# A change to a kernel

A Trainium2 kernel in Tile. Each change is traced through the code before it is run; then its result is given, and at the end why.

## The inputs

From the reference program:

~~~python
D_MODEL = 1024
BATCH = 1
SEQ = 256
DEPTH = 2
PLE_DIM = 256
BLOCK_Q = 128
DIFF_HEADS = 4
DIFF_DK = 64
DIFF_DV = 2 * DIFF_DK
RET_HEADS = 4
RET_DK = 64
RET_DV = 128
RET_CHUNK = 128
FOX_HEADS = 16
FOX_DH = D_MODEL // FOX_HEADS
REL_BUCKETS = 32
REL_MAX_DIST = 128
N_GROUPS = 4
EXPERTS_PER_GROUP = 4
N_EXPERTS = N_GROUPS * EXPERTS_PER_GROUP
TOP_K = 2
D_FF_EXPERT = D_MODEL // 2
DEEPNORM_ALPHA = (2 * DEPTH) ** 0.25
DEEPNORM_BETA = (8 * DEPTH) ** -0.25
LN_EPS = 1e-5
ROPE_BASE = 10000.0
A_QK = DIFF_HEADS * 2 * DIFF_DK
A_V = DIFF_HEADS * DIFF_DV
B_QK = RET_HEADS * RET_DK
B_V = RET_HEADS * RET_DV
EVEN_IN = 2 * A_QK + A_V + 2 * B_QK + 2 * B_V
EVEN_OUT = A_V + B_V
ODD_IN = 3 * FOX_HEADS * FOX_DH + FOX_HEADS
kernel_name = "hybrid_diffattn_retnet_fox_groupmoe"
~~~

The reference program's inputs, by name, type and shape:

~~~text
x: float32 [1, 256, 1024]
p: float32 [2, 1, 256, 256]
rel_bias: float32 [32, 4]
router_w: float32 [1024, 16]
even_w_in: float32 [1, 1024, 3072]
even_w_out: float32 [1, 1024, 1024]
even_lambda: float32 [1, 4, 64]
even_diff_norm: float32 [1, 128]
even_ret_norm: float32 [1, 128]
odd_w_in: float32 [1, 1024, 3088]
odd_b_forget: float32 [1, 16]
odd_w_out: float32 [1, 1024, 1024]
ln_mix_g: float32 [2, 1024]
ln_mix_b: float32 [2, 1024]
ln_ffn_g: float32 [2, 1024]
ln_ffn_b: float32 [2, 1024]
moe_w_gate: float32 [2, 16, 1024, 512]
moe_w_up: float32 [2, 16, 1024, 512]
moe_w_down: float32 [2, 16, 512, 1024]
ple_proj: float32 [2, 256, 1024]
ple_gate: float32 [2, 1024, 1024]
~~~

## The kernel

This version passes the check below. Parts that the changes do not touch are left out, as marked.

~~~python
import math
from contextlib import ExitStack
import numpy as np
import concourse.bass as bass
import concourse.tile as tile
from concourse import mybir
from concourse._compat import with_exitstack
F32 = mybir.dt.float32
FR = mybir.dt.float32r
BF = mybir.dt.bfloat16
F16 = mybir.dt.float16
I32 = mybir.dt.int32
U32 = mybir.dt.uint32
AF = mybir.ActivationFunctionType
OP = mybir.AluOpType
AX = mybir.AxisListType
XSLOT = (0, 1, 4), (3, 0, 4)
D = 1024
S = 256
FF = 512
NE = 16
CAP = 64
ALPHA = 4.0 ** 0.25
EPS = 1e-5
UP = 1024.0
LAM_INIT = 0.8 - 0.6 * math.exp(-0.3 * 0)
NEG = -1e30
DEPTH = 2
NBUF = 18
# ... lines 30 to 36 stand in the diff
EARLY = [("pg", DEPTH - 1, 0, 0), ("pg", DEPTH - 1, 0, 1), ("pg", DEPTH - 1, 1, 0)]
def moe_steps(l):
    def down(p, fh=(0, 1)):
        return [("d", l, e, h) for h in fh for e in UNITS[p]]
# ... lines 41 to 49 stand in the diff
    for fh in range(2):
        out += down(LAST, (fh,))
        if l == DEPTH - 1 and fh == 0:
            out += EARLY
    out.append(("pp", l, 1))
    i = out.index(("u", l, 2, 1))
    return out[:i] + out[i + 2:i + 8] + out[i:i + 2] + out[i + 8:]
def plan():
    out = []
    for l in range(DEPTH):
        if l == 0:
            cols = [0, 512, 1536, 1024, 2048, 2560]
            out += [("ein", c, kh) for c in cols for kh in range(2)]
        else:
            def qk(g):
                return [("oqk", g, kh) for kh in range(2)]
            def v(h):
                return [("ov", h, kh) for kh in range(2)]
            out += qk(0) + v(0) + qk(1) + v(1) + qk(2) + qk(3)
        out += [("wo", l, kh, nh) for kh in range(2) for nh in range(2)]
        out += moe_steps(l)
        out += [k for k in [("pg", l, nh, kh) for nh in range(2) for kh in range(2)] if k not in EARLY]
    return out
PLAN = plan()
NCHUNK = len(PLAN)
def stored():
    moe = [(n, l, e, h) for l in range(DEPTH) for e in range(NE) for n in "gud" for h in range(2)]
    return moe + [k for k in PLAN if k not in set(moe)]
STORED = stored()
AT = {k: i for i, k in enumerate(STORED)}
PLACE = {}
for _l in range(DEPTH):
    _i = PLAN.index(("g", _l, 0, 0))
    for _j, _p in PLACES.items():
        if (_l, _j) != (DEPTH - 1, 79):
            PLACE[_i + _j] = _p
def piece(inp, key):
    n = key[0]
    def kn(w, k0, c0, nk=4, nc=512):
        return w[k0 * 128:(k0 + nk) * 128, c0:c0 + nc].reshape(nk, 128, nc).transpose(1, 0, 2)
    if n == "ein":
        a = kn(inp["even_w_in"][0], 4 * key[2], key[1])
    elif n == "oqk":
        w = inp["odd_w_in"][0]
        g, kh = key[1:]
        a = np.concatenate([kn(w, 4 * kh, 256 * g, nc=256), kn(w, 4 * kh, 1024 + 256 * g, nc=256)], axis=2)
    elif n == "ov":
        a = kn(inp["odd_w_in"][0], 4 * key[2], 2048 + 512 * key[1])
    elif n == "wo":
        w = inp["even_w_out"][0] if key[1] == 0 else inp["odd_w_out"][0]
        a = kn(w, 4 * key[2], 512 * key[3])
    elif n in "gu":
        a = kn(inp["moe_w_gate" if n == "g" else "moe_w_up"][key[1], key[2]], 4 * key[3], 0)
    elif n == "d":
        a = kn(inp["moe_w_down"][key[1], key[2]], 2 * key[3], 0, nk=2, nc=1024)
    elif n == "pp":
        a = np.concatenate([kn(inp["ple_proj"][key[1]], 0, 512 * key[2], nk=2)] * 2, axis=1)
    else:
        a = kn(inp["ple_gate"][key[1]], 4 * key[3], 512 * key[2])
# ... lines 109 to 136 left out
    c[:, C_R:C_R + 96] = (r[:, None] % 32) == (np.arange(96)[None] % 32)
    inv = (10000.0 ** (-np.arange(32, dtype=np.float32) / 32)).astype(np.float32)
    ang = np.arange(256, dtype=np.float32)[:, None] * inv[None]
    cos, sin = np.cos(ang), np.sin(ang)
    ct = np.concatenate([cos, cos], 1).reshape(2, 128, 64)
    st = np.concatenate([-sin, sin], 1).reshape(2, 128, 64)
    c[:, C_CT:C_CT + 128] = ct.transpose(1, 0, 2).reshape(128, 128)
    c[:, C_ST:C_ST + 128] = st.transpose(1, 0, 2).reshape(128, 128)
    e = np.zeros((33, 384), np.float32)
    b = t5_buckets()
    for m in range(384):
        dd = 255 - m
        if dd >= 0:
            e[b[dd], m] = 1
        else:
            e[32, m] = NEG
    lg = np.log1p(-np.exp2(-5.0 - np.arange(4, dtype=np.float64)))
    rel = np.arange(256)[None, :] - r[:, None]
    dt = np.where(rel[:, None, :] >= 0, np.exp(np.maximum(rel, 0)[:, None, :] * lg[None, :, None]), 0.0) * 0.125
    return c, e, dt.astype(np.float32).reshape(128, 1024)
P_MG, P_MB, P_FG, P_FB, P_DG, P_RG, P_BF, P_RW, P_WF, P_END = 0, 16, 32, 48, 64, 65, 66, 67, 323, 579
def params(inp):
    p = np.zeros((128, P_END), np.float32)
    def col(a):
        return a.reshape(2, 8, 128).transpose(2, 0, 1).reshape(128, 16)
    p[:, P_MG:P_MG + 16] = col(inp["ln_mix_g"])
    p[:, P_MB:P_MB + 16] = col(inp["ln_mix_b"])
    p[:, P_FG:P_FG + 16] = col(inp["ln_ffn_g"])
    p[:, P_FB:P_FB + 16] = col(inp["ln_ffn_b"])
    p[:, P_DG] = inp["even_diff_norm"][0]
    p[:, P_RG] = inp["even_ret_norm"][0]
    for i in range(3):
        p[32 * i:32 * i + 16, P_BF] = inp["odd_b_forget"][0]
    rw, wf = (p[:, a:a + 256].reshape(128, 8, 32) for a in (P_RW, P_WF))
    rw[:, :, :16] = inp["router_w"].reshape(8, 128, 16).transpose(1, 0, 2)
    wf[:, :, :16] = inp["odd_w_in"][0][:, 3072:].reshape(8, 128, 16).transpose(1, 0, 2)
    return p
@with_exitstack
def trunk(ctx: ExitStack, tc, w, xT_d, pT_d, prm_d, rows_d, rb_d, cst_d, e_d, dt_d, out):
    nc = tc.nc
    PE, ACT, DVE, POOL = nc.tensor, nc.scalar, nc.vector, nc.gpsimd
    const = ctx.enter_context(tc.tile_pool(name="const", bufs=1))
    big = ctx.enter_context(tc.tile_pool(name="big", bufs=1))
    wp = ctx.enter_context(tc.tile_pool(name="wp", bufs=NBUF * CUT))
    wsp = ctx.enter_context(tc.tile_pool(name="wsp", bufs=NSPL))
    small = ctx.enter_context(tc.tile_pool(name="small", bufs=2))
    psum = ctx.enter_context(tc.tile_pool(name="psum", bufs=4, space=bass.MemoryType.PSUM))
    dram = ctx.enter_context(tc.tile_pool(name="dram", bufs=1, space=bass.MemoryType.DRAM))
    def bank(tag, dt=F32):
        return psum.tile([128, 512], dt, name=tag, tag=tag)
    ahead = {}
    pos = [0]
    def room(n=4):
        return [wp.tile([128, 2048 // CUT], F32, name="wt", tag="wt") for _ in range(n * CUT // 4)]
    def quarters(t):
        return [x[:, j:j + 512] for x in t for j in range(0, x.shape[-1], 512)]
    ranked = {}
    def source(key, c):
# ... lines 195 to 200 stand in the diff
        for _ in range(n):
            i = pos[0]
            if i >= NCHUNK:
                return
            place = PLACE.get(i)
            if place == "split":
                t = [wsp.tile([128, 512], F32, name="wt", tag=g) for g in ("whi", "wlo") for _ in range(2)]
            elif place is None:
                t = room(2 if PLAN[i][0] == "pp" else 4)
            elif place == "late":
                t = [late[0].tile([128, 2048], F32, name="wt", tag="late")]
            else:
                t = [slot(XSLOT[PLAN[i][1]][place], "wt", shape=(128, 2048))]
            c = 0
            for part in t:
                n = part.shape[-1]
                m = 512 if PLAN[i][0] == "d" and PLAN[i][2] in UNITS[LAST] and PLAN[i][3] else n
                for j in range(0, n, m):
                    nc.sync.dma_start(out=part[:, j:j + m], in_=source(PLAN[i], slice(c + j, c + j + m)))
                c += n
            t = quarters(t)
            ahead[PLAN[i]] = t
            pos[0] += 1
    def take(key, drop=True):
        while key not in ahead:
            fetch()
        return ahead.pop(key) if drop else ahead[key]
    late = [None]
    stay = const.tile([128, C_END - C_STAY], F32, name="stay")
    prm = const.tile([128, P_END], F32, name="prm")
    def slot(i, name, dt=F32, shape=(128, 8, S)):
        return big.tile(list(shape), dt, name=name, tag=f"s{i}")
    tmp = slot(2, "tmp", shape=(128, 2048))
    lam_p = tmp[:, 1024:1280]
    em = tmp[0:33, 1280:1664]
    bt = tmp[0:4, 1664:2048]
    cst = tmp[:, 1280:2048]
    rb = const.tile([33, 4], F32, name="rb")
    scr = dram.tile([4, 384], F32, name="scr")
    sap = scr[:, :]
    brev = tmp[:, 0:1024].rearrange("p (h k) -> p h k", h=4)
    x0 = slot(4, "x0")
    for i in range(2):
        ahead[PLAN[i]] = quarters(room())
    pos[0] = 2
    for k in range(8):
        if k < 2 or k % 2 == 0:
            k2 = slice(k, k + (2 if k else 1) - k % 2)
            nc.sync.dma_start(out=x0[:, k2, :], in_=xT_d[:, k2, :])
        c = (k % 4) * 512
        nc.sync.dma_start(out=ahead[PLAN[k // 4]][k % 4], in_=w[AT[PLAN[k // 4]], :, c:c + 512])
    nc.sync.dma_start(out=rb, in_=rb_d)
    nc.sync.dma_start(out=em, in_=e_d)
    mhalf = const.tile([128, 8], F32, name="mhalf")
    DVE.memset(mhalf, -0.5)
    warm = const.tile([128, 1], F32, name="warm")
    def preload(after=None):
        with tc.issue_after(after.ins) if after else ExitStack():
# ... lines 259 to 270 left out
    def centred(l):
# ... lines 272 to 274 left out
        for i, p in enumerate((P_MG, P_MB)):
            DVE.tensor_tensor(gb[:, :, 16 * i:16 * i + 16], rw[:, :, 0:16],
                              prm[:, p + 8 * l:p + 8 * l + 8][:, :, None].to_broadcast([128, 8, 16]), op=OP.mult)
        DVE.tensor_reduce(sums, gb.rearrange("p k e -> p e k"), axis=AX.X, op=OP.add)
        o = bank("w")
        PE.matmul(o[:, 0:32], lhsT=ones, rhs=sums, start=True, stop=True)
        DVE.tensor_copy(rc, o[:, 16:32])
        DVE.scalar_tensor_tensor(rw[:, :, 16:32], o[:, None, 0:16].to_broadcast([128, 8, 16]), -1.0 / D,
# ... lines 283 to 285 left out
    def split(hi, lo, src, after=None, eng=None, first=None):
# ... lines 287 to 291 left out
    def part(key, j, *how):
        if (key, j) not in parted:
            if held and not how:
                how = held.pop(0)
            parted[key, j] = wsplit(take(key, drop=j == 3)[j], *how)
        return parted[key, j]
# ... lines 298 to 300 left out
    def early(keys, after):
        for key in keys:
            for j in range(4):
                t = wp.tile([128, 2048 // CUT], FR, name="wf", tag="wt")
                hi, lo = t[:, 0:512], t[:, 512:1024]
                after = split(hi, lo, take(key, drop=j == 3)[j], after[1], None, after[0])
                parted[key, j] = hi, lo
# ... lines 308 to 337 left out
    def layer_norm_T(acc, dst, g0, b0, two, n2=None, residual=None, parts=None, copies=None, parting=None):
        st = [small.tile([128, 2, 6], F32, name="lnst") for _ in range(2)]
        pw = []
        m2 = small.tile([128, 2, 2], F32, name="lnmv", bufs=1)
        v2, r2, nm = [small.tile([128, 2], F32, name=n, bufs=1) for n in ("lnve", "lnrs", "lnnm")]
        def bn(tt, nh):
            DVE.bn_stats(st[tt][:, nh, :], acc[tt][nh])
        def stats(tt):
# ... lines 346 to 348 left out
            i = DVE.tensor_scalar(v2[:, tt], m2[:, tt, 1], EPS / ALPHA ** 2, 1.0 if parts else UP ** -2, op0=OP.add,
# ... lines 350 to 358 left out
        def own(tt):
            return [two.tile([128, 512], F32, name="tok", tag=("a", "aT", "sT", "sT")[2 * tt + nh], bufs=1 + tt)
# ... lines 361 to 366 left out
        def transposed(src, j):
            pt = bank("w").rearrange("p (b t) -> p b t", b=4)
# ... lines 369 to 381 left out
        def turn_parts(tok):
            at = [(0, 0), (1, 0), (1, 1), (2, 0), (2, 1), (3, 0), (3, 1), (4, 0)]
            pts = [bank("w" if i < 4 else "acc").rearrange("p (b t) -> p b t", b=2) for i in range(5)]
# ... lines 385 to 435 left out
        z = [two.tile([128, 512], F32, name="tok", tag="sT") for _ in range(2)]
# ... lines 437 to 451 left out
        lt, _ = logits_T(rw, [dst], ((0, 128), (128, 256)))
# ... lines 453 to 475 left out
    def logits_T(w32, xs, tiles=((0, S),)):
        o = bank("w")
# ... lines 478 to 486 left out
    def even(x2, y2, acc):
        with ExitStack() as es:
            one = es.enter_context(tc.tile_pool(name="ev1", bufs=1))
            two = es.enter_context(tc.tile_pool(name="ev2", bufs=2))
# ... lines 491 to 493 left out
            def heads_T(dst, c0, scale):
                keys = [("ein", c0, kh) for kh in range(2)]
                bk = [bank("acc") for _ in range(2)]
# ... lines 497 to 501 left out
            pb = bank("w")
# ... lines 503 to 519 left out
            def a_scores(h):
                t = two.tile([128, 2, 384], F32, name="t")
                sb = [bank("w") for _ in range(2)]
# ... lines 523 to 538 left out
                ri = two.tile([128, 2, 2], F32, name="ri", bufs=4)
# ... lines 540 to 546 left out
                pt = bank("w")
# ... lines 548 to 553 left out
            def tok(c0, then={}):
                keys = [("ein", c0, kh) for kh in range(2)]
                bk = [bank("acc") for _ in range(2)]
# ... lines 557 to 573 left out
            for i in range(2):
                o = bank("w")
# ... lines 576 to 582 left out
            for tt in range(2):
# ... lines 584 to 586 left out
                DVE.tensor_tensor(rot[:, tt, :].rearrange("p (h d) -> p h d", d=64), q3,
                                  ctb[:, None, :].to_broadcast([128, 8, 64]), op=OP.mult)
                sw = rot[:, 2 + tt, :].rearrange("p (h d) -> p h d", d=64)
                for i in range(2):
                    DVE.tensor_tensor(sw[:, :, 32 * i:32 * i + 32], q3[:, :, 32 - 32 * i:64 - 32 * i],
                                      stb[:, None, 32 * i:32 * i + 32].to_broadcast([128, 8, 32]), op=OP.mult)
# ... lines 593 to 599 left out
            for i in range(2):
                pt = bank("w").rearrange("p (b t) -> p b t", b=2)
# ... lines 602 to 607 left out
            vb_sb, sg = vg[:, 0:2, :], vg[:, 2:4, :]
# ... lines 609 to 614 left out
            for b in range(2):
                sb = [bank("w") for _ in range(2)]
# ... lines 617 to 633 left out
            DVE.tensor_scalar(gs[:, 0:1], prm[:, P_DG:P_DG + 1], (1.0 - LAM_INIT) / ALPHA, None, op0=OP.mult)
            DVE.tensor_scalar(gs[:, 1:2], prm[:, P_RG:P_RG + 1], 1.0 / ALPHA, None, op0=OP.mult)
            def to_yT(src, k0, g, tt):
                pt = bank("w").rearrange("p (b t) -> p b t", b=4)
# ... lines 638 to 644 left out
            def a_val(tt):
                o = bank("w")
# ... lines 647 to 662 left out
                DVE.tensor_tensor(y.rearrange("p (h d) -> p h d", h=4), o.rearrange("p (h d) -> p h d", h=4),
                                  sc[:, :, None].to_broadcast([128, 4, 128]), op=OP.mult)
                return y
            yb = []
            def b_val(tt):
                o = bank("w")
# ... lines 669 to 691 left out
            for tt in range(2):
                ACT.activation(sg[:, tt, :], gb[tt], AF.Silu)
            x = whole(x2, (POOL, 0, 2), (POOL, 2, 4), (POOL, 4, 6), (POOL, 6, 8))
            for tt in range(2):
                DVE.tensor_tensor(yb[tt], yb[tt], sg[:, tt, :], op=OP.mult)
# ... lines 697 to 708 left out
    def out_proj(l, x, y2, acc, kh, nh, k0=0, k1=4):
        if not acc:
            for tt in range(2):
                acc.append([bank("acc") for _ in range(2)])
# ... lines 713 to 725 left out
    def odd(x2, x, y2, acc):
        with ExitStack() as es:
            one = es.enter_context(tc.tile_pool(name="od1", bufs=1))
            two = es.enter_context(tc.tile_pool(name="od2", bufs=2))
# ... lines 730 to 736 left out
            def forget():
                pz = bank("w")
                PE.matmul(pz[0:96, 0:256], lhsT=sumr, rhs=zt.pop(), start=True, stop=True)
                bf = prm[0:96, P_BF:P_BF + 1]
                az, mz = [two.tile([128, 384], F32, name="z", tag="p", bufs=4)[0:96, 0:256] for _ in range(2)]
# ... lines 742 to 748 left out
                part = two.tile([128, 384], BF, name="z", tag="p", bufs=4)[0:96, 0:256]
# ... lines 750 to 759 left out
            def values(vh):
                keys = [("ov", vh, kh) for kh in range(2)]
                bk = [bank("acc") for _ in range(2)]
# ... lines 763 to 766 left out
            def qk_proj(g, then={}):
                keys = [("oqk", g, kh) for kh in range(2)]
                bk = [bank("acc") for _ in range(2)]
# ... lines 770 to 775 left out
            def scores(g, b, q, k):
                sb = [bank("w") for _ in range(2)]
# ... lines 778 to 783 left out
                for i in range(2):
                    h = 4 * g + 2 * b + i
                    s = sb[i]
                    PE.matmul(s[:, 0:256], lhsT=sel[:, h:h + 1].to_broadcast([96, 128]), rhs=cum3, start=False, stop=True,
                              skip_group_check=True)
                    PE.matmul(s[:, 256:384], lhsT=sel[:, h:h + 1].to_broadcast([96, 128]), rhs=cum3[:, 0:128], start=False, stop=True,
                              skip_group_check=True)
                    nm = two.tile([128, 2], F32, name="nm", bufs=4)
                    p = two.tile([128, 384], F32, name="p", bufs=4)
# ... lines 793 to 795 left out
                    rs = two.tile([128, 2], F32, name="rs", bufs=4)
# ... lines 797 to 799 left out
                    ri = two.tile([128, 2], F32, name="ri", bufs=4)
# ... lines 801 to 805 left out
            def turn(ps):
                for i in range(2):
                    pt = bank("w")
# ... lines 809 to 816 left out
            def values_T(g, b, pT):
                o = bank("w")
# ... lines 819 to 826 left out
                ACT.activation(yh[:, blk, :], o[:, 0:256], AF.Copy, scale=1.0 / ALPHA)
                DVE.scalar_tensor_tensor(yl[:, blk, :], o[:, 0:256], 1.0 / ALPHA, yh[:, blk, :],
# ... lines 829 to 874 left out
    def router(l, lt, rstd, finish, keep, residual, two):
        lb = bank("w")
        lg = lb[:, 0:32].rearrange("p (t e) -> p t e", t=2)
        for tt in range(2):
            lm = PE.matmul(lg[:, tt, :], lhsT=lt[:, tt * 128:(tt + 1) * 128], rhs=sumr[:, 16 * tt:16 * tt + 16], start=True, stop=True)
        def new(shape, name, dt=F32):
            return small.tile([128] + shape, dt, name=name, bufs=1)
        lq = new([16], "r_lq")
        DVE.scalar_tensor_tensor(lq, lg[:, 1, :], rstd, rc, op0=OP.mult, op1=OP.add)
        nm = new([2], "r_nm")
        ex = new([2, 16], "r_e")
        rs = new([2], "r_rs")
        for tt, t in ((0, lg[:, 0, :]), (1, lq)):
            DVE.tensor_reduce(nm[:, tt:tt + 1], t, axis=AX.X, op=OP.max, negate=True)
            i = ACT.activation(ex[:, tt, :], t, AF.Exp, bias=nm[:, tt:tt + 1], accum_out=rs[:, tt:tt + 1])
        with tc.issue_after(lm.ins):
            residual(3, 8)
        rest = finish(i)
        residual(8, 12)
        e4 = ex.rearrange("p t (g a) -> p (t g) a", g=4)
        sm = new([8, 6], "r_sm")
        DVE.tensor_tensor(sm[:, :, 0:2], e4[:, :, 0:2], e4[:, :, 2:4], op=OP.add)
        DVE.tensor_tensor(sm[:, :, 2:4], e4[:, :, 0:4:2], e4[:, :, 1:4:2], op=OP.add)
        DVE.tensor_tensor(sm[:, :, 4:5], e4[:, :, 0:1], e4[:, :, 3:4], op=OP.add)
        DVE.tensor_tensor(sm[:, :, 5:6], e4[:, :, 1:2], e4[:, :, 2:3], op=OP.add)
        gs = new([2, 4], "r_gs")
        DVE.tensor_reduce(gs.rearrange("p t g -> p (t g)"), sm, axis=AX.X, op=OP.max)
        gm, g2 = new([2], "r_gm"), new([2], "r_g2")
        c4, o1 = new([2, 4], "r_c4"), new([2, 4], "r_o1")
        DVE.tensor_reduce(gm, gs, axis=AX.X, op=OP.max)
        for tt in range(2):
            DVE.scalar_tensor_tensor(c4[:, tt, :], gs[:, tt, :], gm[:, tt:tt + 1], w4, op0=OP.is_equal, op1=OP.mult)
        DVE.tensor_reduce(g2, c4, axis=AX.X, op=OP.max)
        DVE.tensor_tensor(o1, c4, g2[:, :, None].to_broadcast([128, 2, 4]), op=OP.subtract)
        pm = new([8, 4], "r_pm")
        DVE.scalar_tensor_tensor(pm, o1.rearrange("p t g -> p (t g)")[:, :, None].to_broadcast([128, 8, 4]), 2.0, e4,
                                 op0=OP.mult, op1=OP.add)
        pm2 = pm.rearrange("p (t g) a -> p t (g a)", t=2)
        m8, x8 = new([2, 8], "r_m8"), new([2, 8], "r_x8", U32)
        for tt in range(2):
            DVE.max(out=m8[:, tt, :], in_=pm2[:, tt, :])
        for tt in range(2):
            DVE.max_index(out=x8[:, tt, :], in_max=m8[:, tt, :], in_values=pm2[:, tt, :])
        eq = new([2, 2, 16], "r_eq")
        for tt in range(2):
            DVE.tensor_tensor(eq[:, tt], i16[:, None, :].to_broadcast([128, 2, 16]),
                              x8[:, tt, 0:2, None].to_broadcast([128, 2, 16]), op=OP.is_equal)
        M = keep.tile([128, 2, 16], BF, name="r_M")
        DVE.tensor_tensor(M, eq[:, :, 0, :], eq[:, :, 1, :], op=OP.add)
        pp = bank("w")
        pv = pp[:, 0:32].rearrange("p (t e) -> p t e", t=2)
        PE.matmul(pv[:, 0, :], lhsT=strictb, rhs=M[:, 0, :], start=True, stop=True)
        PE.matmul(pv[:, 1, :], lhsT=onesb, rhs=M[:, 0, :], start=True, stop=False)
        pm = PE.matmul(pv[:, 1, :], lhsT=strictb, rhs=M[:, 1, :], start=False, stop=True)
        with tc.issue_after(pm.ins):
            residual(12, 16)
        pos = keep.tile([128, 2, 16], F32, name="r_pos")
        DVE.scalar_tensor_tensor(pos, pv, 1.0, M, op0=OP.add, op1=OP.mult)
        cnt = pp[:, 32:48]
        for tt in range(2):
            PE.matmul(cnt, lhsT=onesb, rhs=M[:, tt, :], start=tt == 0, stop=tt == 1)
# ... lines 936 to 946 stand in the diff
                              in_[:, :, None, FIXED:].to_broadcast([128, 2, NS, NS]), op=OP.mult)
            DVE.tensor_reduce(out[:, :, FIXED:], prod, axis=AX.X, op=OP.add)
        def order(behind):
            with tc.issue_after(behind):
                DVE.tensor_copy(load, cnt)
                DVE.scalar_tensor_tensor(key[:, 0, 0:NS], load[:, FIXED:], 16.0, i16[:, 0:NS], op0=OP.mult, op1=OP.subtract)
# ... lines 953 to 964 stand in the diff
            DVE.reciprocal(ri, rs)
            pr = new([2, 2], "r_pr")
            DVE.tensor_tensor(pr, m8[:, :, 0:2], ri[:, :, None].to_broadcast([128, 2, 2]), op=OP.mult)
            gsum = new([2], "r_gsum")
            DVE.tensor_tensor(gsum, pr[:, :, 0], pr[:, :, 1], op=OP.add)
            DVE.reciprocal(gsum, gsum)
            DVE.tensor_tensor(pr, pr, gsum[:, :, None].to_broadcast([128, 2, 2]), op=OP.mult)
            e2 = eq.rearrange("p t j e -> p (t j) e")
            DVE.tensor_tensor(e2, e2, pr.rearrange("p t j -> p (t j)")[:, :, None].to_broadcast([128, 4, 16]), op=OP.mult)
            gate = keep.tile([128, 2, 16], F32, name="r_gate")
            DVE.tensor_tensor(gate, eq[:, :, 0, :], eq[:, :, 1, :], op=OP.add)
# ... lines 976 to 982 stand in the diff
            fm = small.tile([1, 16], F32, name="r_fm")
# ... lines 984 to 994 stand in the diff
            def gather(q):
                sl[q] = two.tile([128, 2, 8 * CAP], F16, name="sel", tag="a" if q else "aT", bufs=1)[:, :, 0:4 * CAP]
                xg[q] = slot(xs, "xg")
                return select(q, sl[q])
            def together(q):
                us = UNITS[2 * q:2 * q + 2]
                return [us[0] + us[1]] if len(us) == 2 and us[1] == (us[0][-1] + 1, us[0][-1] + 2) else us
            def select(q, sel):
                c = 0
                for es in together(q):
                    n, p = len(es), pos if q == 0 else spos
                    s = LIGHT if es in UNITS and n == 4 else CAP
                    for tt in range(2):
                        i = DVE.tensor_tensor(sel[:, tt, c:c + n * s].rearrange("p (e s) -> p e s", e=n),
                                              slots[:, None, 0:s].to_broadcast([128, n, s]),
                                              p[:, tt, es[0]:es[0] + n, None].to_broadcast([128, n, s]), op=OP.is_equal)
                    c += n * s
                return i
            def rows(q, kbs):
                xt, sel = xg[q], sl[q]
                n = 128 * len(UNITS[2 * q:2 * q + 2])
                os = {kb: bank("w").rearrange("p (b s) -> p b s", b=2)[:, :, 0:n] for kb in kbs}
                for tj in ((0, 1, 2), (3,)):
                    for kb, b, i in [(kb, b, i) for kb in kbs for b in range(2) for i in tj]:
                        tt, j, k = i // 2, i % 2, 2 * kb + b
                        PE.matmul(os[kb][:, b, :], lhsT=n2[j][:, tt, k * 128:(k + 1) * 128], rhs=sel[:, tt, 0:n],
                                  start=b == 0 and i == 0, stop=i == 3, skip_group_check=True)
                for kb in kbs:
                    o = os[kb]
                    for b in range(2):
                        k = 2 * kb + b
                        g, be = prm[:, g0 + k:g0 + k + 1], prm[:, b0 + k:b0 + k + 1]
                        if kb % 2:
                            DVE.tensor_scalar(xt[:, k, 0:n], o[:, b, :], g, be, op0=OP.mult, op1=OP.add)
# ... lines 1029 to 1048 stand in the diff
                sT[q] = st
                gg = two.tile([128, 2], F32, name="gg")
# ... lines 1051 to 1063 stand in the diff
                for n in ("g", "u"):
                    if n == "u" and between:
                        between()
                    ps[n] = o = bank("w")
                    ws = {}
                    for kh in range(2):
                        for i, e in enumerate(UNITS[p]):
                            ws[i, kh] = take((n, l, e, kh))
                    for k in range(8):
                        if n == "g" and k == 4 and amid:
                            amid()
                        for i in range(len(UNITS[p])):
                            m = 128 // len(UNITS[p])
                            c = (p % 2) * 128 + m * i
                            PE.matmul(o[m * i:m * i + m, :], lhsT=xg[p // 2][:, k, c:c + m],
                                      rhs=ws[i, k // 4][k % 4], start=k == 0, stop=k == 7)
                return ps
            def act(ps):
                a = two.tile([128, FF], F32, name="a", bufs=1)
                ACT.activation(a, ps["g"], AF.Silu)
                DVE.tensor_tensor(a, a, ps["u"], op=OP.mult)
                return a
            def act_T(p, a):
                pt = bank("w")
                for f in range(4):
                    PE.transpose(pt[:, f * 128:(f + 1) * 128], a[:, f * 128:(f + 1) * 128], ident)
                t = two.tile([128, 4, 128], F32, name="aT", bufs=1)
                DVE.tensor_copy(t.rearrange("p f s -> p (f s)"), pt)
                aT[p] = t
            def down(p):
                ws = {}
                for fh in range(2):
                    for i, e in enumerate(UNITS[p]):
                        ws[i, fh] = take(("d", l, e, fh))
                ob = [bank("w") for _ in range(2)]
                steps = [(f, nh, i) for f in range(4) for nh in range(2) for i in range(len(UNITS[p]))]
                m = 128 // len(UNITS[p])
                if p == LAST:
                    steps.sort(key=lambda s: (s[0] // 2, s[2]))
                for f, nh, i in steps:
                            PE.matmul(ob[nh][m * i:m * i + m, :], lhsT=aT[p][:, f, m * i:m * i + m],
                                      rhs=ws[i, f // 2][2 * (f % 2) + nh],
                                      start=f == 0, stop=f == 3)
                y2 = []
                gg = gsl[p // 2][:, p % 2:p % 2 + 1]
                for nh in range(2):
                    yh, yl = [wsp.tile([128, 512], FR, name=n, tag=n) for n in ("whi", "wlo")]
                    with ExitStack() as es:
                        if last:
                            for i in last:
                                es.enter_context(tc.issue_after(i.ins))
                        last[:] = (ACT.activation(yh, ob[nh], AF.Copy, scale=gg),
                                   DVE.scalar_tensor_tensor(yl, ob[nh], gg, yh, op0=OP.mult, op1=OP.subtract))
                    y2.append((yh, yl))
                return y2
            def scatter(p, y2):
                for nh in range(2):
                    for tt in range(2):
                        for i in range(2):
                            j = PE.matmul(acc[tt][nh], lhsT=sT[p // 2][:, p % 2, tt * 128:(tt + 1) * 128],
                                          rhs=y2[nh][i], start=False,
                                          stop=p == LAST and i == 1, skip_group_check=True)
# ... lines 1126 to 1134 stand in the diff
                for j in range(4):
                    o = bank("w").rearrange("p (b t) -> p b t", b=2)
                    hT.append(wsp.tile([128, 2, S], F32, name="ohT", tag="wlo"))
                    for b in range(2):
                        k = 2 * j + b
                        for tt in range(2):
                            for i in range(2):
                                PE.matmul(o[:, b, tt * 128:(tt + 1) * 128], lhsT=n2[i][:, tt, k * 128:(k + 1) * 128],
                                          rhs=id16, start=i == 0, stop=i == 1, skip_group_check=True)
                        ACT.activation(hT[j][:, b, :], o[:, b, :], AF.Identity, bias=prm[:, b0 + k:b0 + k + 1],
                                       scale=prm[:, g0 + k:g0 + k + 1])
                pieces = w[0:DEPTH * NE * 6].rearrange("(x j) p (k c) -> x j p k c", j=6, k=4)
                downs = w.rearrange("x p (r c) -> x p r c", r=4)
                with tc.For_i(0, 4 * NE) as it:
                    e, f = [nc.s_assert_within(v, 0, m, skip_runtime_bounds_check_because="of 64 steps, four to an expert")
                            for v, m in ((it >> 2, NE - 1), (it & 3, 3))]
                    gu = {}
                    for j in range(4):
                        gu[j] = wsp.tile([128, 4, 128], F32, name="ow", tag="whi")
                        nc.gpsimd.dma_start(out=gu[j], in_=pieces[bass.ds(e + l * NE, 1), j, :, :, bass.ds(f * 128, 128)])
                    oe = T([128, 2], F32, name="oe", tag="oe", bufs=1)
                    DVE.tensor_copy(oe, og[:, :, bass.ds(e, 1)])
                    ob = bank("w")
                    for tt in range(2):
                        PE.matmul(ob[:, tt * 128:(tt + 1) * 128], lhsT=oe[:, tt:tt + 1].to_broadcast([128, 128]), rhs=ident,
                                  start=tt == 0, stop=True, skip_group_check=True)
                    o = bank("w")
                    for i in range(2):
                        for k in range(8):
                            PE.matmul(o[:, i * S:(i + 1) * S], lhsT=gu[2 * i + k // 4][:, k % 4, :], rhs=hT[k // 2][:, k % 2, :],
                                      start=i == 0 and k == 0, stop=k == 7, skip_group_check=True)
                    at = T([128, S], F32, name="oa", tag="a", bufs=1)
                    ACT.activation(at, o[:, 0:S], AF.Silu)
                    DVE.tensor_tensor(at, at, o[:, S:2 * S], op=OP.mult)
                    DVE.tensor_tensor(at, at, ob[:, 0:S], op=OP.mult)
                    for nh in range(2):
                        wt = wsp.tile([128, 512], F32, name="ow", tag="whi")
                        nc.gpsimd.dma_start(out=wt, in_=downs[bass.ds((e + l * NE) * 6 + 4 + nc.s_assert_within(f >> 1, 0, 1, skip_runtime_bounds_check_because="of four"), 1), :, bass.ds(nc.s_assert_within((f & 1) * 2 + nh, 0, 3, skip_runtime_bounds_check_because="of four"), 1), :])
                        for tt in range(2):
                            PE.matmul(acc[tt][nh], lhsT=at[:, tt * 128:(tt + 1) * 128], rhs=wt, start=False, stop=False,
                                      skip_group_check=True)
            def pp(half, pT, ppT):
                wpp = take(("pp", l, half))
                out = []
                if l == DEPTH - 1:
                    for tt in range(2):
                        pb = bank("w")
                        for k in range(2):
                            PE.matmul(pb, lhsT=pT[:, k, tt * 128:(tt + 1) * 128], rhs=wpp[k], start=k == 0, stop=k == 1)
                        out.append((ppT.rearrange("p (t h q) s -> p t h (q s)", t=2, h=2)[:, tt, half, :], pb))
                    return out
                for kb in (2 * half, 2 * half + 1):
                    pb = bank("w").rearrange("p (b t) -> p b t", b=2)
                    for b in range(2):
                        for k in range(2):
                            c = (2 * kb + b) % 4 * 128
                            PE.matmul(pb[:, b, :], lhsT=wpp[k][:, c:c + 128], rhs=pT[:, k, :],
                                      start=k == 0, stop=k == 1, skip_group_check=True)
                    out.append((ppT[:, 2 * kb:2 * kb + 2, :], pb))
                return out
            def broadcast():
                gb = slot(XSLOT[l][0], "gb", shape=(128, 2, 2, 512))
                for j, p in enumerate((P_FG, P_FB)):
                    for nh in range(2):
                        o = bank("w")
                        for b in range(4):
                            c = p + 8 * l + 4 * nh + b
                            PE.transpose(o[:, b * 128:(b + 1) * 128], prm[:, c:c + 1].to_broadcast([128, 128]), ident)
# ... lines 1203 to 1209 left out
            for p in range(len(UNITS)):
# ... lines 1211 to 1214 left out
                if p:
                    y2 = down(p - 1)
# ... lines 1217 to 1224 left out
                if p == 4:
                    fetch(11)
                    rv = nc.values_load(fi, min_val=0, max_val=1)
# ... lines 1228 to 1233 left out
                if p == PPAT:
                    pT = slot(XSLOT[l][1], "pT", shape=(128, 2, S))
                    nc.gpsimd.dma_start(out=pT, in_=pT_d[l])
                    ppT = keep.tile([128, 8, S], F32, name="ppT", tag="late")
                    for o in pp(0, pT, ppT):
                        DVE.tensor_scalar(*o, 0.5, None, op0=OP.mult)
            with tc.issue_after(scatter(LAST, down(LAST)).ins):
                return ppT, pp(1, pT, ppT), gb
    def ple(l, h2T, h22, ppT):
        x2 = slot(3, "xh", FR), slot(0, "xl", FR)
        x0 = Blocks(room())
        def gates(nh):
            keys = [("pg", l, nh, kh) for kh in range(2)]
            gb = [bank("acc") for _ in range(2)]
# ... lines 1248 to 1256 left out
        for nh, key in ((0, ("pg", l, 1, 0)), (1, ("oqk", 0, 0))):
            gb = gates(nh)
            prepare([key])
# ... lines 1260 to 1262 left out
    def ple_out(l, toks, after, h22, pp, gb):
        fetch(4)
        h, xs = [[t for _ in range(2) for t in room(2)] for _ in range(2)]
# ... lines 1266 to 1276 left out
        def mix(g, tt, nh, c, eng=DVE):
# ... lines 1278 to 1284 left out
        for nh in range(2):
            keys = [("pg", l, nh, kh) for kh in range(2)]
            gs = [bank("w" if i > 1 else "acc")[:, 0:u[1].stop - u[1].start] for i, u in enumerate(units[nh])]
# ... lines 1288 to 1304 left out
    for l in range(DEPTH):
        acc, y2 = [], []
        (even if l == 0 else odd)(*((x2,) if l == 0 else (x2, x0)), y2, acc)
        with ExitStack() as es:
            keep = es.enter_context(tc.tile_pool(name=f"mk{l}", bufs=1))
            two = es.enter_context(tc.tile_pool(name=f"mo{l}", bufs=2))
            late[0] = keep
# ... lines 1312 to 1316 left out
            def residual(i0, i1):
                for i in range(i0, i1):
                    tt, k = i // 8, i % 8
                    if len(z2) == tt:
                        z2.append([bank("acc") for _ in range(2)])
# ... lines 1322 to 1326 left out
            ppT, copies, gb = moe(l, hT, n2, acc, keep, two, hs, residual, *lgt)
# ... lines 1328 to 1335 left out
def kernel(**inputs):
# ... lines 1337 to 1340 left out
    arrays = {
        "in_w_dram": np.stack([piece(inp, k) for k in STORED]),
        "in_xT_dram": inp["x"][0].T.reshape(8, 128, S).transpose(1, 0, 2),
# ... lines 1344 to 1359 left out
~~~

## The check

Each version is built for the chip and then run in the instruction-level simulator with its race detector on. The run must end, and the outputs must be finite and agree with the reference within bounds. A version can fail by a data race, a semaphore race, a deadlock, NaN or inf, wrong values, a read of memory that it has not written, or a refusal by the build. The simulator fills memory that was never written with NaN and refuses most reads of bytes that still belong to an earlier tile. Tile gives a tile its slot at its first write; tiles of one tag take their slots in the order in which the code first writes them, while other ready work may be reordered; a deadlock over slots is found when the kernel is built.

## Change 1, to the kernel above

~~~diff
--- before.py
+++ after.py
@@ -30,7 +30,7 @@
 CUT = 2
 NSPL = 4
 PPAT = 5
-FIXED, LIGHT = 4, 32
+FIXED, LIGHT = 6, 32
 UNITS = [(0, 1), (2, 3), (4, 5), (6, 7), (8, 9), (12, 13, 14, 15), (10, 11)]
 LAST = len(UNITS) - 1
 PLACES = {20: "split", 21: "split", **{j + i: n for j in (14, 37, 58) for i, n in enumerate((0, 1, "late"))}, 79: 0, 22: 2}
@@ -41,9 +41,7 @@
     out = []
     for p in range(len(UNITS)):
         out += [(n, l, e, kh) for n in ("g", "u") for kh in range(2) for e in UNITS[p]]
-        if p == 1:
-            out += down(0) + down(1)
-        elif p > 2:
+        if p:
             out += down(p - 1)
         if p == PPAT:
             out.append(("pp", l, 0))
@@ -195,6 +193,8 @@
         if key[0] in ("g", "u", "d") and key[2] >= FIXED:
             l = key[1]
             of = w[(l * NE + FIXED) * 6:(l + 1) * NE * 6].rearrange("(x j) p c -> x j p c", j=6)
+            if callable(ranked[l]):
+                ranked[l] = ranked[l]()
             return of[bass.ds(ranked[l][key[2] - FIXED], 1), "gud".index(key[0]) * 2 + key[3], :, c]
         return w[AT[key], :, c]
     def fetch(n=1):
@@ -936,11 +936,11 @@
         NS = NE - FIXED
         tmp = two.tile([128, 512], F32, name="r_tmp", tag="a", bufs=1)
         key = tmp[:, 0:32].rearrange("p (i e) -> p i e", i=2)
-        perm = tmp[:, 32:176].rearrange("p (r e) -> p r e", r=NS)
-        prod = tmp[:, 176:464].rearrange("p (t r e) -> p t r e", t=2, r=NS)
+        perm = tmp[:, 32:32 + NS * NS].rearrange("p (r e) -> p r e", r=NS)
+        prod = tmp[:, 176:176 + 2 * NS * NS].rearrange("p (t r e) -> p t r e", t=2, r=NS)
         load = tmp[:, 464:480]
         far = tmp[:, 480:496].rearrange("p (i r) -> p i r", i=2)
-        rank = tmp[:, 496:512].bitcast(U32).rearrange("p (i r) -> p i r", i=2)
+        rank = keep.tile([128, 16], U32, name="r_rank")
         spos = keep.tile([128, 2, 16], F32, name="r_spos")
         def arranged(out, in_):
             DVE.tensor_tensor(prod, perm[:, None].to_broadcast([128, 2, NS, NS]),
@@ -953,12 +953,13 @@
             DVE.tensor_scalar(key[:, 1, 0:NS], key[:, 0, 0:NS], -1.0, None, op0=OP.mult)
             for i in range(2):
                 DVE.max(out=far[:, i, :], in_=key[:, i, 0:NS])
-                DVE.max_index(out=rank[:, i, :], in_max=far[:, i, :], in_values=key[:, i, 0:NS])
-            _, ranked[l] = nc.values_load_multi_w_load_instructions(
-                rank[0:1].rearrange("p i r -> p (i r)")[:, 0:NS], engines=[mybir.EngineType.SP], min_val=0, max_val=NS - 1,
-                skip_runtime_bounds_check_because="indices of the largest of so many")
+                DVE.max_index(out=rank[:, i * (NS - 4):i * (NS - 4) + 8], in_max=far[:, i, :], in_values=key[:, i, 0:NS])
+            ranked[l] = lambda: nc.values_load_multi_w_load_instructions(
+                rank[0:1, 0:NS], engines=[mybir.EngineType.SP], min_val=0, max_val=NS - 1,
+                skip_runtime_bounds_check_because="indices of the largest of so many")[1]
             DVE.tensor_tensor(perm, i16[:, None, 0:NS].to_broadcast([128, NS, NS]),
-                              rank.rearrange("p i r -> p (i r)")[:, 0:NS, None].to_broadcast([128, NS, NS]), op=OP.is_equal)
+                              rank[:, 0:NS, None].to_broadcast([128, NS, NS]), op=OP.is_equal)
+            DVE.tensor_copy(spos[:, :, 0:FIXED], pos[:, :, 0:FIXED])
             arranged(spos, pos)
         def later():
             ri = new([2], "r_ri")
@@ -976,7 +977,7 @@
             sgate = keep.tile([128, 2, 16], F32, name="r_sgate")
             DVE.tensor_copy(sgate[:, :, 0:FIXED], gate[:, :, 0:FIXED])
             arranged(sgate, gate)
-            cap = keep.tile([128, 16], F32, name="r_cap")
+            cap = tmp[:, 496:512]
             DVE.memset(cap, float(CAP))
             DVE.tensor_scalar(cap[:, FIXED:], key[:, 1, 0:NS], far[:, 1, 3:4], None, op0=OP.is_ge)
             DVE.tensor_scalar(cap[:, FIXED:], cap[:, FIXED:], float(LIGHT - CAP), float(CAP), op0=OP.mult, op1=OP.add)
@@ -984,11 +985,14 @@
             DVE.tensor_tensor(fm, load[0:1], cap[0:1], op=OP.is_gt)
             fi = keep.tile([1, 1], I32, name="r_fi")
             DVE.tensor_reduce(fi, fm, axis=AX.X, op=OP.max)
-            return gate, sgate, cap, fi
+            beyond = prod.rearrange("p t r e -> p (t r e)")[:, 0:32].rearrange("p (t e) -> p t e", t=2)
+            DVE.tensor_tensor(beyond, pos, cap[:, None, :].to_broadcast([128, 2, 16]), op=OP.is_gt)
+            DVE.scalar_tensor_tensor(gate, beyond, 1.0 / ALPHA, gate, op0=OP.mult, op1=OP.mult)
+            return gate, sgate, fi
         return pos, spos, order, later, rest
     def moe(l, hT, n2, acc, keep, two, xs, residual, *lt):
             pos, spos, order, later, rest = router(l, *lt, keep, residual, two)
-            gate = sgate = cap = fi = None
+            og = sgate = fi = None
             g0, b0 = P_MG + 8 * l, P_MB + 8 * l
             xg, sl, aT, sT, gsl = {}, {}, {}, {}, {}
             last = []
@@ -1029,20 +1033,20 @@
                         else:
                             ACT.activation(xt[:, k, 0:n], o[:, b, :], AF.Identity, bias=be, scale=g)
             def back(q, after=None):
-                nonlocal gate, sgate, cap, fi
+                nonlocal og, sgate, fi
                 if q == 0:
                     with tc.issue_after(after):
-                        gate, sgate, cap, fi = later()
+                        og, sgate, fi = later()
                 s32 = two.tile([128, 2, 4 * CAP], F32, name="sel", tag="a", bufs=1)
                 select(q, s32)
                 o = bank("w").rearrange("p (b t) -> p b t", b=2)
-                og = bank("w")
+                sg = bank("w")
                 us = UNITS[2 * q:2 * q + 2]
                 for b in range(len(us)):
                     for tt in range(2):
                         c = slice(b * 128, (b + 1) * 128)
                         PE.transpose(o[:, b, tt * 128:(tt + 1) * 128], s32[:, tt, c], ident)
-                        PE.matmul(og[:, 16 * b:16 * b + 16], lhsT=s32[:, tt, c], rhs=sgate[:, tt, :],
+                        PE.matmul(sg[:, 16 * b:16 * b + 16], lhsT=s32[:, tt, c], rhs=sgate[:, tt, :],
                                   start=tt == 0, stop=tt == 1, skip_group_check=True)
                 st = two.tile([128, 2, 256], FR, name="sT")
                 DVE.tensor_copy(st[:, 0:len(us)], o[:, 0:len(us)])
@@ -1051,13 +1055,13 @@
                 if len(together(q)) < len(us):
                     for i in range(2):
                         r, c = slice(64 * i, 64 * i + 64), us[0][i]
-                        DVE.tensor_scalar(gg[r], og[r, c:c + 19:18], 1.0 / ALPHA, None, op0=OP.mult)
+                        DVE.tensor_scalar(gg[r], sg[r, c:c + 19:18], 1.0 / ALPHA, None, op0=OP.mult)
                 else:
                     for b, es in enumerate(us):
                         n = 128 // len(es)
                         for i, e in enumerate(es):
                             r = slice(n * i, n * i + n)
-                            DVE.tensor_scalar(gg[r, b:b + 1], og[r, 16 * b + e:16 * b + e + 1], 1.0 / ALPHA, None, op0=OP.mult)
+                            DVE.tensor_scalar(gg[r, b:b + 1], sg[r, 16 * b + e:16 * b + e + 1], 1.0 / ALPHA, None, op0=OP.mult)
                 gsl[q] = gg
             def gate_up(p, between, amid=None):
                 ps = {}
@@ -1126,9 +1130,6 @@
                 return j
             def overflow():
                 T = two.tile
-                og = T([128, 2, 16], F32, name="og", tag="og", bufs=1)
-                DVE.tensor_tensor(og, pos, cap[:, None, :].to_broadcast([128, 2, 16]), op=OP.is_gt)
-                DVE.scalar_tensor_tensor(og, og, 1.0 / ALPHA, gate, op0=OP.mult, op1=OP.mult)
                 id16 = T([128, 128], F16, name="id16", tag="id16", bufs=1)
                 DVE.tensor_copy(id16, ident)
                 hT = []
~~~

### Trace

**Step 1. Hunks.**
- `FIXED` 4→6, so `NS = NE - FIXED` goes 12→10.
- `moe_steps`: the down chunks of unit 1 move behind unit 2's gate and up chunks. `PLACES` stays, so places may land on other chunks.
- `source`: `ranked[l]` may be a callable, run at the first ranked chunk.
- Router: `perm` and `prod` are sized by `NS`; `rank` moves from `tmp[:, 496:512]` to a `keep` tile.
- `order`: `max_index` writes at offset `i * (NS - 4)`; the register load is deferred; `spos[:, :, 0:FIXED]` is copied.
- `later`: `cap` goes into `tmp[:, 496:512]`; `beyond` is new in `prod`; `gate` is overwritten and returned as `og`.
- `back`: the bank `og` becomes `sg`.
- `overflow`: its own `og` computation goes.

**Step 2. Is the rank list a permutation?** `NS - 4 = 6`. Trip i=0 writes the indices of the eight largest keys to columns 0:8. Trip i=1 writes the indices of the eight smallest, smallest first, to columns 6:14. Columns 0..5 then hold the six largest. Columns 6..9 hold the four smallest, once trip 1 has overwritten 6 and 7. The key is `load*16 - i16`, loads being integers, so keys are distinct as far as `i16` counts 0..15; its definition is left out. Six plus four are ten different experts. The two writes overlap, so their order matters: both are VectorE writes to one tile, and Tile tracks write after write. Columns 14 and 15 are never written, but the readers take `rank[0:1, 0:NS]` and `rank[:, 0:NS, None]`, columns 0..9. Each `max` has ten inputs for eight outputs. Column 6 starts at byte 24, a multiple of 4, which meets the start-alignment rule of the Trainium skill's SBUF page.

**Step 3. Do units fit these ranks?** Unit (12,13,14,15) maps to ranks 6..9, the four lightest. `far[:, 1, 3:4]` is the fourth largest negated key, so `is_ge` marks those same four for `LIGHT`. Units (6,7), (8,9), (10,11) map to ranks 0,1, 2,3 and 4,5. Experts 4 and 5 are now fixed.

**Step 4. Who writes the columns of experts 4 and 5 in `spos`?** `select` takes `spos` for q=1, whose units are (4,5) and (6,7). `arranged` writes only `out[:, :, FIXED:]`, columns 6..15. The added `tensor_copy` writes 0..5, so all 16 are written before use. `sgate` has its own copy of 0:FIXED. `together(1)` still joins (4,5) with (6,7), giving `es[0]=4, n=4`: columns 4..7 of `spos`, two fixed and two ranked.

**Step 5. The scratch tile.** `key` 0:32, `perm` 32:132, `prod` 176:376, `load` 464:480, `far` 480:496, `cap` 496:512. Nothing overlaps. `beyond` takes 176:208 inside `prod`, after `arranged(sgate, gate)` has read `prod`; both are VectorE work on one tracked tile. Does `tmp` live too long in tag "a", `bufs=1`? The passing `later` already reads `key`, `far` and `load` from it, the last being `fm`. The new reads follow directly in the same function, before `back` writes `s32` in that tag. No later tile in "a" falls between old and new last reads.

**Step 6. Does overwriting `gate` spoil a reader?** `arranged(sgate, gate)` and the copy to `sgate` precede it in the code, so they see the unscaled values. The new value is `(pos > cap) / ALPHA * gate`, the same product the removed lines made. `pos`, `cap` and `gate` all use the original expert numbers, and the loop reads `og[:, :, bass.ds(e, 1)]` by original number. `nonlocal og` binds in `back`, while `overflow` no longer assigns it and reads the outer name. `sg` replaces every printed bank use. Whether lines 1211 to 1233 name `cap` or `gate` is not visible. All new operands are SBUF tiles on VectorE.

**Step 7. The plan by number.** Before the final swap, old positions 16.. were d0 16–19, d1 20–23, gu2 24–31, gu3 32–39. New are d0 16–19, gu2 20–27, d1 28–31, gu3 32–39. The swap moves positions 14 and 15, `u(2,1)` and `u(3,1)`, behind the next six. The new list is:
- 14–17: d0.
- 18, 19: `g(4,0)`, `g(5,0)`.
- 20, 21: `u(2,1)`, `u(3,1)`.
- 22, 23: `g(4,1)`, `g(5,1)`.
- 24–27: u of 4 and 5.
- 28–31: d1.

From 32 on nothing shifts, so places 37–39, 58–60 and 79 hold the same chunks. Places 14–16 and the "split" at 20, 21 also keep theirs. Only place 22 changes, from `d(2,fh1)` to `g(4,1)`. All are 2048 columns wide, so the shapes suit.

**Step 8. Can slots deadlock?** Consumption is gu1, d0, gu2, d1, gu3, by `gate_up(p)` followed by `down(p - 1)`. The new plan follows this more closely than the old, where d1 was loaded before gu2 but read after it. `wt` has 36 tiles, two a chunk, room for 18 chunks. At p=1, `take(u(2,1))` fetches through 20; d0 and two gate chunks wait meanwhile, well within that. Place 22 uses slot s4. Its reader is now `gate_up(2)` instead of `down(1)`, so the slot is released earlier. Could `xg[1]` share s4 and wait on it? `xs` is set in left-out lines. Were it s4, the old plan would already have had `xg[1]`, which `gate_up(2)` reads, and `d(2,fh1)`, which `down(1)` reads, in one slot, and likely could not have been built. So `xs` is likely another slot.

**Step 9. The deferred load.** The first key with expert 6 or more sits at position 32. In the old plan the first ranked expert, 4, sat at 24. Fetches at given positions therefore need `ranked[l]` later than before, and any fetch that found it set still does. The callable runs while the `in_` argument of `dma_start` is built, so the loads precede that DMA in the code. It returns element `[1]`, the list that `_, ranked[l]` used to unpack, and is replaced by its result, so it runs once per layer. `rank` stays in `keep` until the layer's `ExitStack` closes, and its read happens by `gate_up(3)`. That is before the printed `if p == 4` reads `fi` for the conditional, so the load cannot first appear inside that block. Tile orders it after the VectorE writes. The wait on SP cannot close a cycle through the chunks behind it: `rank` comes from the router, which needs none of experts 6 and up.

**Step 10. Addresses and space.** `of` starts at `(l*16 + 6)*6` and spans ten experts; indices 0..9 stay inside, and `max_val` is 9. `keep` gains 64 bytes for `rank` and loses 64 for `cap`; `two` loses `og`.

**Step 11. Weighing.** No fault was found in the printed lines. The riskiest new access is the deferred SP read of `rank`. It is closed by the `keep.tile` that outlives it and by position 32 lying behind the old first ranked position. Next is `spos` for experts 4 and 5, closed by the added copy. The remaining doubt rests on left-out lines around the fetches and the conditional. The forecast is a pass.

Verdict before the run: it passes the check (chance of passing: 88 in 100).

### Result

The version passed the check. It also gave the right result on a Trainium2 chip.

## Why change 1 passed

A near version read memory that it had not written, or went out of bounds:

~~~text
RuntimeError: Attempt to read data for sbuf tensor r_spos_1489 (id: 266) accessed memory that's potentially conflicting with
  - dt_125 (line 491, id: 22)
~~~

From that version to this one:

~~~diff
--- before.py
+++ after.py
@@ -960,4 +960,5 @@
             DVE.tensor_tensor(perm, i16[:, None, 0:NS].to_broadcast([128, NS, NS]),
                               rank[:, 0:NS, None].to_broadcast([128, NS, NS]), op=OP.is_equal)
+            DVE.tensor_copy(spos[:, :, 0:FIXED], pos[:, :, 0:FIXED])
             arranged(spos, pos)
         def later():
~~~

Raising `FIXED` from 4 to 6 turns experts 4 and 5 into unranked ones. `select(1, ...)` still uses `spos` for units (4, 5) and (6, 7): `together(1)` joins them, so it reads columns 4..7. `arranged(spos, pos)` writes only `out[:, :, FIXED:]`, columns 6..15. With `FIXED` at 4 that left columns 0..3 unwritten, and no printed reader of `spos` touched those, since q = 0 takes `pos`.

The added `DVE.tensor_copy(spos[:, :, 0:FIXED], pos[:, :, 0:FIXED])` fills columns 0..5, so all four columns are written first. It is also the right value: the fixed experts keep their own numbers, as `sgate` does by its own copy.

The near version differs by this line alone. Its message, a read of `r_spos_1489` "potentially conflicting with" `dt_125`, fits bytes of columns 4 and 5 that still belonged to the earlier tile. The message does not name the reading instruction; it is likely the `is_equal` in `select`.

The deciding rule, that the simulator refuses most reads of bytes still belonging to an earlier tile, comes from the check's description and the message. The other moves hold on the printed lines: columns 0..9 of `rank` form a permutation, provided that `i16`, whose definition is left out, counts 0..15, and `gate` is overwritten after its last printed unscaled use.

The trace in hindsight. Step 4 decided it: columns 4..7 are read, `arranged` writes 6..15, and the copy adds 0..5; the near run confirms it. Steps 8 and 9 partly rested on left-out lines: the order of `gate_up` and `down`, the slot behind `xs` (inferred from an assumed refusal by the build), and what the router needs. The pass settles that this build has no slot deadlock, and that no left-out line needing the removed `cap` broke it. The ranking in step 11 put the deferred SP read first, although the read of `spos` is the access that the near run, without the copy, shows to fail.

To carry over. When a constant that divides direct from permuted columns moves, list every reader of the permuted tile and check that each newly direct column has a writer before that read.
